# A change to a kernel

A Trainium2 kernel in Tile for eight cores. Each change is traced through the code before it is run; then its result is given, and at the end why.

## The inputs

From the reference program:

~~~python
D_MODEL = 1024
BATCH = 1
SEQ = 512
DEPTH = 2
CHUNK = 64
N_MIXERS = 2
RWKV_HEAD = 64
RWKV_HEADS = D_MODEL // RWKV_HEAD
DECAY_LORA = 64
AAA_LORA = 64
MV_LORA = 32
GATE_LORA = 160
GN_EPS = 64e-5
CONV_WIDTH = 31
FFN_CONV_WIDTH = 3
D_FF = 2816
MEM_TOKENS = 256
XATTN_HEADS = 4
XATTN_HEAD_DIM = D_MODEL // XATTN_HEADS
NORM_EPS = 1e-6
LN_EPS = 1e-5
kernel_name = 'hybrid_rwkv7_conformer_memxattn_trunk'
_drawn_inputs = setup_float32
~~~

## The kernel

This version passes the check below. Parts that the changes do not touch are left out, as marked.

~~~python
from contextlib import ExitStack
import numpy as np
import ml_dtypes
import concourse.bass as bass
from concourse import mybir
F32 = mybir.dt.float32
BF = mybir.dt.bfloat16
HF = mybir.dt.float16
FR = mybir.dt.float32r
A = mybir.AluOpType
AF = mybir.ActivationFunctionType
AX = mybir.AxisListType
C8 = ("core_a", "core_b", "hbm")
C4 = ("core_a", "core_b")
G8 = [list(range(8))]
EC = float(np.exp(-0.5))
def _dbg(*a):
    pass
def input_shard_spec():
    return {
        "mem": (None, "hbm", None),
        "rwkv_w_r": (None, None, C8),
# ... lines 23 to 59 left out
def kernel(tc, ins, outs):
    nc = tc.nc
    out = outs[0]
    V, S, P, T = nc.vector, nc.scalar, nc.gpsimd, nc.tensor
# ... lines 64 to 66 left out
    ET = mybir.EngineType
    ms_ctx = tc.manual_schedule(engines={ET.Activation, ET.SP, ET.PE, ET.DVE, ET.Pool})
    ctab = nc.inline_tensor(_const_table(), name="ctab")
    NCT = 128 * 5 + 512 + 768 + 128 + 64
    with (
        tc.tile_pool(name="cst", bufs=1) as cp,
        tc.tile_pool(name="big", bufs=3) as bigp,
        tc.tile_pool(name="wrk", bufs=1) as wp,
# ... lines 75 to 78 left out
    ):
        S.preload_act_table_set("natural_log_exp_and_others")
        def dep(inst, prev):
            tc.add_manual_dep(inst.ins, prev.ins.name,
                              mybir.DependencyInfo(mybir.DependencyClass.Sync, mybir.DependencyReason.DATA), reason="gate")
        kp_ = st_l.enter_context(tc.tile_pool(name="wkv", bufs=1))
        ap_ = st_r.enter_context(tc.tile_pool(name="pha", bufs=1, side="right"))
        def ps(nm):
            return pp.tile([128, 512], F32, tag="b", name=nm)
        def psb(nm, dt=HF):
            return pp.tile([128, 1024], dt, tag="b", name=nm)
        def ag(dst, src, pat, kw="repeat"):
            with tc.collective(replica_groups=G8, shared_outs=[dst], sems=1) as cc:
                (recv,) = cc.sems
                inc = cc.remote_dma_broadcast_einops(dst, src, remote_sem=recv, **{kw: pat})
                cc.wait_inc(recv, inc, acquire=[dst])
        def bc(ap, n):
            return ap.unsqueeze(len(ap.shape)).broadcast_to(list(ap.shape) + [n])
        sd = nc.sync.dma_start
        xt = ap_.tile([128, 4, 1024], BF, name="xt")
        xsrc = ins["x"][0].rearrange("(b p) d -> b p d", p=128)
        sd(out=xt[:, 0], in_=xsrc[0])
        CT = cp.tile([128, NCT], BF, name="CT")
# ... lines 102 to 105 left out
        BO = CT[:, 128:256]
        CENT = CT[:, 256:384]
        BOM = CT[:, 384:512]
        ONESD = CT[:, 512:640]
        MA = CT[:, 640:1152]
        LV = [CT[:, 1152 + 128 * l:1152 + 128 * (l + 1)] for l in range(6)]
        LV0T = CT[:, 1920:2048]
        I64 = CT[:, 2048:2112]
        gv = cp.tile([128, 2, 13, 4], BF, name="gv")
# ... lines 115 to 118 left out
        wk0 = ap_.tile([128, 2, 4, 128], BF, name="wk0")
        wr0 = ap_.tile([128, 2, 4, 128], BF, name="wr0")
        wv0 = ap_.tile([128, 2, 4, 128], BF, name="wv0")
        w1w = ap_.tile([128, 2, 4, 64], BF, name="w1w")
        w1a = ap_.tile([128, 2, 4, 64], BF, name="w1a")
        w1g = ap_.tile([128, 2, 4, 160], BF, name="w1g")
        def ldw(t, n):
            sd(out=t[:].rearrange("p a j c -> p a (j c)"), in_=ins[n][0].rearrange("(a p j) c -> p a (j c)", a=2, p=128))
        rows = ap_.tile([48, 128], BF, name="rows")
        V.memset(rows[:], 0.0)
        wag2 = ap_.tile([128, 3, 128], BF, name="wag2")
# ... lines 130 to 138 left out
        sd(out=rows[3:4, :], in_=ins["rwkv_k_a"][:, :])
        ldw(wv0, "rwkv_w_v")
        sd(out=rows[4:5, :], in_=ins["rwkv_ln_g"][:, :])
        sd(out=rows[5:6, :], in_=ins["rwkv_ln_b"][:, :])
# ... lines 143 to 147 left out
        def load_xw(l, pool):
            wq = pool.tile([128, 8, 256], BF, tag="wq", name="wq")
            wk = pool.tile([128, 8, 256], BF, tag="wk", name="wk")
            wv = pool.tile([128, 8, 256], BF, tag="wv", name="wv")
            wo = pool.tile([128, 2, 1024], BF, name="wo")
            h256 = (pid // 2) * 256
            def ld_q():
                for a in range(2):
                    yield sd(out=wq[:, a * 4:a * 4 + 4], in_=ins["xattn_w_q"][l, a * 512:a * 512 + 512].rearrange("(p j) e -> p j e", p=128))
            def ld_kv(t, o_):
                for a in range(2):
                    yield sd(out=t[:, a * 4:a * 4 + 4],
                             in_=ins["xattn_w_kv"][l][a * 512:a * 512 + 512, bass.ds(h256 + o_, 256)].rearrange("(p j) e -> p j e", p=128))
            def ld_o():
                yield sd(out=wo[:], in_=ins["xattn_w_o"][l].rearrange("(c p) d -> p c d", p=128))
            return (wq, wk, wv, wo), (ld_q, lambda: ld_kv(wk, 0), lambda: ld_kv(wv, 1024), ld_o)
        def run_ld(fns, gate=None):
            for fn in fns:
                for d_ in fn():
                    if gate is not None:
                        dep(d_, gate)
        def load_win(l, gate=None):
            win = rp.tile([128, 8, 2, 352], BF, tag="win", name="win")
            for a in range(2):
                for g in range(2):
                    d_ = sd(out=win[:, a * 4:a * 4 + 4, g, :],
                            in_=ins["ffn_w_in"][l][a * 512:a * 512 + 512, bass.ds(pid * 352 + g * 2816, 352)].rearrange("(p j) c -> p j c", p=128))
                    if gate is not None:
                        dep(d_, gate)
            return win
        def load_wout(l, mbs, gate=None, qs=(0, 1, 2, 3), t=None):
            ts = []
            src = ins["ffn_w_out"][l].rearrange("(r q) d -> q r d", r=8)
            for mb in mbs:
                n = min(128, 352 - mb * 128)
                if t is None or len(mbs) > 1:
                    t = rp.tile([128, 8, 1024], BF, tag=f"wout{mb}", name=f"wout{mb}")
                for q in qs:
                    d_ = sd(out=t[0:n, 2 * q:2 * q + 2], in_=src[mb * 128:mb * 128 + n, 2 * q:2 * q + 2])
                    if gate is not None:
                        dep(d_, gate)
                ts.append(t)
            return ts
        wrm = cp.tile([128, 512], BF, name="wrm")
        V.memset(wrm[:], 0.0)
        def warm(n, cols=512):
            pw_ = ps("warm")
            for _ in range(n):
                T.matmul(pw_[:, 0:cols], wrm[:, 0:128], wrm[:, 0:cols], start=True, stop=True)
        warm(10)
        eps6 = cp.tile([128, 1], F32, name="eps6")
        V.memset(eps6[:], 1e-6)
        epsgn = cp.tile([128, 1], F32, name="epsgn")
        V.memset(epsgn[:], 64e-5)
        eps5 = cp.tile([128, 1], F32, name="eps5")
        V.memset(eps5[:], 1e-5)
        b10 = cp.tile([128, 1], F32, name="b10")
        V.memset(b10[:], float(10.0 * np.log(2.0)))
        mhalf = cp.tile([128, 4], F32, name="mhalf")
        V.memset(mhalf[:], -0.5)
        one1 = cp.tile([1, 64], BF, name="one1")
        V.memset(one1[:], 1.0)
        hT = ap_.tile([128, 8, 513], HF, name="hT")
        V.memset(hT[:, :, 0:1], 0.0)
        lpay = ap_.tile([128, 3, 64], HF, name="lpay")
        V.memset(lpay[:, 2, :], 0.0)
        scm = kp_.tile([128, 8, 64], BF, name="scm")
        V.memset(scm[:], 1.0)
        V.memset(scm[:, :, 0:1], 0.0)
        PP = kp_.tile([128, 8, 65], F32, name="PP")
        V.memset(PP[:, :, 0:1], 1.0)
        MB = kp_.tile([128, 8, 128], HF, name="MB")
        V.memset(MB[:, 0:2, :], 0.0)
        BZt = kp_.tile([128, 4, 2, 2, 64], HF, name="BZt")
        KZt = kp_.tile([128, 4, 2, 2, 64], HF, name="KZt")
        GT = kp_.tile([128, 8, 2, 64], HF, name="GT")
        HH = kp_.tile([128, 8, 2, 64], F32, name="HH")
        for t in (BZt, KZt, GT, HH):
            P.memset(t[:], 0.0)
        idh = cp.tile([128, 128], HF, name="idh")
        idf = cp.tile([128, 128], F32, name="idf")
        PM = cp.tile([128, 2, 64], F32, name="PM")
        ssA = wp.tile([128, 4], F32, name="ssA")
        rsA = wp.tile([128, 4], F32, name="rsA")
        junk = wp.tile([128, 1024], BF, name="junk")
        junk2 = ap_.tile([128, 1024], BF, tag="t2k", name="junk2")
        def sq_act(b):
            S.activation(junk[:], xt[:, b], AF.Square, accum_out=ssA[:, b:b + 1])
        def sq_dve(b):
            V.scalar_tensor_tensor(junk2[:], xt[:, b], 1.0, xt[:, b], A.mult, A.mult, accum_out=ssA[:, b:b + 1])
        def rsq(b):
            S.activation(rsA[:, b:b + 1], ssA[:, b:b + 1], AF.Ln, bias=eps6[:], scale=1.0 / 1024.0)
            S.activation(rsA[:, b:b + 1], rsA[:, b:b + 1], AF.Exp, scale=-0.5)
        def scl(b):
            V.tensor_scalar(xt[:, b].bitcast(HF), xt[:, b], rsA[:, b:b + 1], None, A.mult)
        def tpo(b):
            hb = xt[:, b].bitcast(HF).rearrange("p (a f j) -> p a f j", a=2, j=4)
            tp = psb(f"tpA{b}")
            for a in range(2):
                for j in range(4):
                    kc = a * 4 + j
                    T.transpose(tp[:, kc * 128:kc * 128 + 128], hb[:, a, :, j], idh[:])
            return tp
        def evA(b, tp, cpy):
            cpy(hT[:, :, 1 + b * 128:1 + b * 128 + 128], tp[:].rearrange("p (k t) -> p k t", k=8))
        sq_act(0)
        rsq(0)
        V.tensor_copy(idh[:], ident)
        sq_dve(1)
        sq_act(2)
        rsq(1)
        rsq(2)
        scl(0)
        tp0 = tpo(0)
        sq_dve(3)
        scl(1)
        scl(2)
        evA(0, tp0, S.copy)
        rsq(3)
        S.preload_act_table_set("exp_and_others")
        warm(2)
        tp1 = tpo(1)
        scl(3)
        evA(1, tp1, S.copy)
        warm(1)
        tp2 = tpo(2)
        evA(2, tp2, V.tensor_copy)
        tp3 = tpo(3)
        gf = cp.tile([128, 2, 13, 4], F32, name="gf")
        gmu = ap_.tile([128, 2, 6, 4], F32, name="gmu")
        gm1 = ap_.tile([128, 2, 6, 4], F32, name="gm1")
        P.tensor_copy(gf[:, :, 0:2], gv[:, :, 0:2])
        P.tensor_copy(gf[:, :, 7:13], gv[:, :, 7:13])
        g0b = gf[:, :, 0:1, :].broadcast_to([128, 2, 6, 4])
        P.tensor_tensor(gmu[:], gf[:, :, 7:13], g0b, A.mult)
        P.tensor_tensor(gm1[:], g0b, gmu[:], A.subtract)
        wsc = {}
        for nm, t, mi_ in (("k", wk0, 2), ("r", wr0, 0)):
            prv = ap_.tile([128, 8, 128], HF, name=f"wp_{nm}")
            for a in range(2):
                P.tensor_tensor(prv[:, a * 4:a * 4 + 4], t[:, a], bc(gmu[:, a, mi_, :], 128), A.mult)
            for a in range(2):
                if nm != "v":
                    P.tensor_tensor(t[:, a].bitcast(HF), t[:, a], bc(gm1[:, a, mi_, :], 128), A.mult)
            wsc[nm] = (t[:].bitcast(HF).rearrange("p a j c -> p (a j) c"), prv)
        evA(3, tp3, V.tensor_copy)
        _dbg(nc, "hT", hT[:, :, 1:513])
        xw0, xl0 = load_xw(0, ap_)
        sd(out=wag2[0:64, 0, :], in_=ins["rwkv_w2"][0])
        sd(out=wag2[64:128, 0, :], in_=ins["rwkv_a2"][0])
        sd(out=xt[:, 0], in_=ins["mem"][0])
        sd(out=CT[:, 256:], in_=ctab[:, 256:])
        sd(out=xt[:, 1], in_=ins["mem_norm_g"][:].partition_broadcast(128))
        memt = xt[:, 0]
        gmem = xt[:, 1]
        def proj(nm, mid=None):
            p_ = ps(f"pj_{nm}")
            cur, prv = wsc[nm]
            for kc in range(8):
                T.matmul(p_[:], prv[:, kc, :], hT[:, kc, 0:512], start=kc == 0, stop=False)
            for kc in range(8):
                if kc == (2 if nm == "r" else 5) and mid:
                    mid()
                T.matmul(p_[:], cur[:, kc, :], hT[:, kc, 1:513], start=False, stop=kc == 7)
            return p_
        own = ap_.tile([128, 8, 65], HF, name="own")
        V.tensor_copy(own[:], hT[:, :, bass.ds(pid * 64, 65)])
        xx = ap_.tile([128, 8, 64], HF, name="xx")
        V.tensor_tensor(xx[:], own[:, :, 0:64], own[:, :, 1:65], A.subtract)
        og = ap_.tile([128, 8, 64], HF, name="og")
        mix = {nm: ap_.tile([128, 8, 64], HF, name=f"mx_{nm}") for nm in "wag"}
        for kc in range(8):
            S.activation(og[:, kc], own[:, kc, 1:65], AF.Copy, scale=gf[:, kc // 4, 0, kc % 4:kc % 4 + 1])
        for kc in range(4):
            S.activation(mix["a"][:, kc], xx[:, kc], AF.Copy, scale=gmu[:, 0, 4, kc:kc + 1])
        for nm, i, parts in (("w", 1, (0, 1)), ("g", 5, (0, 1)), ("a", 4, (1,))):
            for a in parts:
                V.tensor_tensor(mix[nm][:, a * 4:a * 4 + 4], xx[:, a * 4:a * 4 + 4], bc(gmu[:, a, i, :], 64), A.mult)
        for nm in "wga":
            V.tensor_tensor(mix[nm][:], mix[nm][:], og[:], A.add)
        pk = proj("k")
        pv_ps = psb("pv_ps", BF)
        T.transpose(pv_ps[:, 0:48], rows[:], ident[0:48, 0:48])
        pv = cp.tile([128, 48], F32, name="pv")
        V.tensor_copy(pv[:], pv_ps[:, 0:48])
        w0h = cp.tile([128, 4], F32, name="w0h")
        V.tensor_scalar(w0h[:, 2:3], pv[:, 2:3], -1.0, None, A.mult)
        V.tensor_scalar(w0h[:, 0:2], pv[:, 0:2], 0.5, None, A.mult)
        V.tensor_scalar(w0h[:, 3:4], pv[:, 3:4], 0.5, None, A.mult)
        V.tensor_copy(idf[:], ident)
        V.tensor_tensor(PM[:, 0], ident[:, 0:64], ident[:, 64:128], A.add)
        V.tensor_scalar(PM[:, 1], PM[:, 0], 1.0 / 1024.0, None, A.mult)
        V.tensor_scalar(PM[:, 0], PM[:, 0], 1.0 / 1024.0, None, A.mult)
        ka1 = cp.tile([128, 1], F32, name="ka1")
        V.tensor_scalar(ka1[:], w0h[:, 3:4], -1.0, 1.0, A.mult, A.add)
        l1a = ps("l1a")
        l1g = ps("l1g")
        for kc in range(8):
            T.matmul(l1a[0:64, 0:64], w1w[:, kc // 4, kc % 4, :], mix["w"][:, kc, :], start=kc == 0, stop=kc == 7)
        for kc in range(8):
            T.matmul(l1a[64:128, 0:64], w1a[:, kc // 4, kc % 4, :], mix["a"][:, kc, :], start=kc == 0, stop=kc == 7)
        for kc in range(8):
            T.matmul(l1g[:, 0:64], w1g[:, kc // 4, kc % 4, 0:128], mix["g"][:, kc, :], start=kc == 0, stop=kc == 7)
        for kc in range(8):
            l1i = T.matmul(l1g[0:32, 64:128], w1g[:, kc // 4, kc % 4, 128:160], mix["g"][:, kc, :], start=kc == 0, stop=kc == 7)
        sqk = kp_.tile([128, 512], BF, tag="s1", name="sqk")
        S.activation(sqk[:], pk[:], AF.Square, scale=w0h[:, 2:3])
        kkn = kp_.tile([128, 512], F32, tag="f1", name="kkn")
        ssk = ps("ssk")
        T.matmul(ssk[:], BO, sqk[:], start=True, stop=True)
        S.activation(lpay[0:64, 1, :], l1a[0:64, 0:64], AF.Tanh)
        tg = ap_.tile([128, 2, 64], F32, name="tg")
        S.activation(tg[:, 0], l1g[:, 0:64], AF.Tanh, scale=0.5)
        S.activation(tg[0:32, 1], l1g[0:32, 64:128], AF.Tanh, scale=0.5)
        S.copy(lpay[64:128, 1, :], l1a[64:128, 0:64])
        rk_ = kp_.tile([128, 512], F32, tag="f2", name="rk_")
        V.tensor_scalar(lpay[:, 0, :], tg[:, 0], 0.5, 0.5, A.mult, A.add)
        V.tensor_scalar(lpay[0:32, 2, :], tg[0:32, 1], 0.5, 0.5, A.mult, A.add)
        V.tensor_scalar(rk_[:], ssk[:], 1e-24, None, A.max)
        V.tensor_scalar(kkn[:], pk[:], w0h[:, 2:3], None, A.mult)
        lall = ap_.tile([128, 8, 3, 64], HF, name="lall")
        prv = ap_.tile([128, 8, 128], HF, name="wp_v")
        with tc.collective(replica_groups=G8, shared_outs=[lall[:]], sems=1) as cc:
            inc = cc.remote_dma_broadcast_einops(lall[:], lpay[:], remote_sem=cc.sems[0], repeat="R p c f -> S p R c f")
            for a in range(2):
                P.tensor_tensor(prv[:, a * 4:a * 4 + 4], wv0[:, a], bc(gmu[:, a, 3, :], 128), A.mult)
            cc.wait_inc(cc.sems[0], inc, acquire=[lall[:]])
        ssm = wp.tile([128, 2], F32, name="ssm")
        V.scalar_tensor_tensor(junk[:], memt, 1.0, memt, A.mult, A.mult, accum_out=ssm[:, 0:1])
        for a in range(2):
            V.tensor_tensor(wv0[:, a].bitcast(HF), wv0[:, a], bc(gm1[:, a, 3, :], 128), A.mult)
        wsc["v"] = (wv0[:].bitcast(HF).rearrange("p a j c -> p (a j) c"), prv)
        S.preload_act_table_set("natural_log_exp_and_others")
        S.activation(rk_[:], rk_[:], AF.Ln, scale=float(2.0 ** 20))
        S.activation(rk_[:], rk_[:], AF.Exp, scale=-0.5, bias=b10[:])
        S.preload_act_table_set("exp_and_others")
        k_bf = kp_.tile([128, 512], HF, tag="s4", name="k_bf")
        an = kp_.tile([128, 512], HF, name="an")
        V.tensor_tensor(an[:], kkn[:], rk_[:], A.mult)
        V.tensor_scalar(ssm[:, 1:2], ssm[:, 0:1], 1.0 / 1024.0, 1e-6, A.mult, A.add)
        P.tensor_tensor(ssm[:, 0:1], ssm[:, 1:2], mhalf[:, 0:1], A.pow)
        mb_ = ap_.tile([128, 2, 128, 4], HF, tag="t2k", name="mb_")
        mbf = mb_[:].rearrange("p a f j -> p (a f j)")
        zw = ps("zw")
        za = ps("za")
        zwi = []
        def zwa():
            zwi.append(T.matmul(zw[:], wag2[0:64, 0, :], lall[0:64, :, 1, :], start=True, stop=True))
            T.matmul(za[:], wag2[64:128, 0, :], lall[64:128, :, 1, :], start=True, stop=True)
        pr = proj("r", zwa)
        r_bf = kp_.tile([128, 512], HF, name="r_bf")
        sd(out=wag2[:, 1, :], in_=ins["rwkv_g2"][0, 0:128])
        sd(out=wag2[0:32, 2, :], in_=ins["rwkv_g2"][0, 128:160])
        run_ld(xl0[0:1], l1i)
        run_ld(xl0[1:4], zwi[0])
        for a in range(2):
            sd(out=gv[:, a, 2:4], in_=ins["norm_xattn_g"][:, a * 512:a * 512 + 512].rearrange("l (p j) -> p l j", p=128))
        xown = cp.tile([128, 512], BF, name="xown")
        for a in range(2):
            sd(out=xown[a * 64:a * 64 + 64, :], in_=ins["x"][0][bass.ds(pid * 64, 64), a * 512:a * 512 + 512])
        w_o = bigp.tile([128, 8, 1024], BF, tag="big", name="w_o")
        for q in range(4):
            sd(out=w_o[:, 2 * q:2 * q + 2], in_=ins["rwkv_w_o"][0].rearrange("(r p) d -> p r d", p=128)[:, 2 * q:2 * q + 2])
        gown = cp.tile([128, 4, 512], BF, name="gown")
        for i, g_ in enumerate((ins["norm_ffn_g"][0], ins["norm_mix_g"][1], ins["norm_ffn_g"][1], ins["final_norm_g"])):
            for a in range(2):
                sd(out=gown[a * 64:a * 64 + 64, i, :], in_=g_[a * 512:a * 512 + 512].partition_broadcast(64))
        fdr = wp.tile([12, 352], BF, name="fdr")
        for l in range(2):
            for g in range(2):
                sd(out=fdr[l * 6 + g * 3:l * 6 + g * 3 + 3, :],
                   in_=ins["ffn_dw"][l][:, bass.ds(pid * 352 + g * 2816, 352)])
        lgb = cp.tile([128, 2, 8], BF, name="lgb")
        sd(out=lgb[:, 0], in_=ins["conv_ln_g"][0].rearrange("(r p) -> p r", p=128))
        sd(out=lgb[:, 1], in_=ins["conv_ln_b"][0].rearrange("(r p) -> p r", p=128))
        tw = kp_.tile([128, 512], F32, tag="f1", name="tw")
        S.activation(tw[:], zw[:], AF.Tanh, bias=w0h[:, 0:1], scale=0.5)
        ta = kp_.tile([128, 512], HF, tag="s5", name="ta")
        S.activation(ta[:], za[:], AF.Tanh, bias=w0h[:, 1:2], scale=0.5)
        S.copy(k_bf[:], pk[:])
        S.copy(r_bf[:], pr[:])
        V.tensor_scalar(tw[:], tw[:], -0.5 * EC, -0.5 * EC, A.mult, A.add)
        L = kp_.tile([128, 512], F32, tag="f2", name="L")
        V.tensor_tensor_scan(L[:], scm[:].rearrange("p c t -> p (c t)"), tw[:], 0.0, A.mult, A.add)
        c3 = lambda ap: ap.rearrange("p (c t) -> p c t", c=8)
        Pinv = kp_.tile([128, 512], F32, name="Pinv")
        S.activation(PP[:, :, 1:65], c3(L[:]), AF.Exp)
        S.activation(Pinv[:], L[:], AF.Exp, scale=-1.0)
        PC = PP[:, :, 64:65]
        _dbg(nc, "P", PP[:, :, 1:65])
        an_a = kp_.tile([128, 512], HF, tag="s3", name="an_a")
        V.tensor_scalar(an_a[:], ta[:], -0.5, -0.5, A.mult, A.add)
        bvec = kp_.tile([128, 512], HF, tag="s2", name="bvec")
        V.tensor_tensor(bvec[:], an[:], an_a[:], A.mult)
        bt = kp_.tile([128, 512], FR, name="bt")
        kt = kp_.tile([128, 512], FR, name="kt")
        AR = kp_.tile([128, 4, 2, 128], FR, name="AR")
        q4 = lambda ap: ap.rearrange("p (c q) t -> p c q t", c=4)
        arv = lambda i: AR[:, :, i, :].rearrange("p c (q t) -> p c q t", q=2)
        fac = kp_.tile([128, 512], HF, tag="s1", name="fac")
        P.tensor_scalar(fac[:], ta[:], w0h[:, 3:4], ka1[:], A.mult, A.add)
        kp = kp_.tile([128, 512], HF, tag="kp", name="kp")
        P.tensor_tensor(kp[:], k_bf[:], fac[:], A.mult)
        P.tensor_tensor(arv(1), q4(c3(r_bf[:])), q4(PP[:, :, 1:65]), A.mult)
        V.tensor_tensor(arv(0), q4(c3(an[:])), q4(PP[:, :, 0:64]), A.mult)
        V.tensor_tensor(bt[:], bvec[:], Pinv[:], A.mult)
        P.tensor_tensor(kt[:], kp[:], Pinv[:], A.mult)
        V.scalar_tensor_tensor(mbf, memt, ssm[:, 0:1], gmem, A.mult, A.mult)
        v_bf = kp_.tile([128, 512], HF, name="v_bf")
        bh = kp_.tile([128, 512], HF, tag="s5", name="bh")
        kh = kp_.tile([128, 512], HF, name="kh")
        rkp = kp_.tile([128, 512], HF, name="rkp")
        dPC = kp_.tile([128, 8, 64], HF, name="dPC")
        g_bf = kp_.tile([128, 512], HF, name="g_bf")
        def xpre_q(l, xw, copy=True):
            wq = xw[0]
            wqT = wp.tile([128, 2, 8, 128], BF, name="wqT")
            fs = []
            for ec in range(2):
                tq = psb(f"tq{l}{ec}", BF)
                for kc in range(8):
                    T.transpose(tq[:, kc * 128:kc * 128 + 128], wq[:, kc, ec * 128:ec * 128 + 128], ident)
                fs.append(lambda ec=ec, tq=tq: S.copy(wqT[:, ec].rearrange("p k t -> p (k t)"), tq[:]))
                if copy:
                    fs[-1]()
            return wqT if copy else (wqT, fs)
        def xpre_kv(l, xw, parts=((0, 0), (0, 1), (1, 0), (1, 1)), pkv=None):
            if pkv is None:
                pkv = ps(f"pkv{l}")
            for i, ec in parts:
                for kc in range(8):
                    T.matmul(pkv[:, (2 * i + ec) * 128:(2 * i + ec) * 128 + 128], xw[1 + i][:, kc, ec * 128:ec * 128 + 128],
                             memT[:, kc, :], start=kc == 0, stop=kc == 7)
            if (1, 1) not in parts:
                return pkv
            kvT = wp.tile([128, 4, 128], HF, name="kvT")
            S.copy(kvT[:].rearrange("p c m -> p (c m)"), pkv[:])
            return kvT
        def xpre_a(l, wqT, kvT, parts=(0, 1), Ao=None, dve=False):
            if Ao is None:
                Ao = wp.tile([128, 8, 128], HF, name="Ao")
            for a in parts:
                pA = ps(f"pA{l}{a}")
                for j in range(4):
                    kc = a * 4 + j
                    for ec in range(2):
                        T.matmul(pA[:, j * 128:j * 128 + 128], wqT[:, ec, kc, :], kvT[:, ec, :], start=ec == 0, stop=ec == 1)
                if dve:
                    V.tensor_tensor(Ao[:, a * 4:a * 4 + 4], pA[:].rearrange("p (j m) -> p j m", j=4), bc(gx[:, a, l, :], 128), A.mult)
                    continue
                for j in range(4):
                    S.activation(Ao[:, a * 4 + j], pA[:, j * 128:j * 128 + 128], AF.Copy, scale=gx[:, a, l, j:j + 1])
            return Ao
        def xpre_b(l, xw, kvT):
            wo = xw[3]
            Bo = wp.tile([128, 1024], HF, name="Bo")
            for a in range(2):
                pB = ps(f"pB{l}{a}")
                for ec in range(2):
                    T.matmul(pB[:], kvT[:, 2 + ec, :], wo[:, ec, a * 512:a * 512 + 512], start=ec == 0, stop=ec == 1)
                S.copy(Bo[:, a * 512:a * 512 + 512], pB[:])
            return Bo
        AB = kp_.tile([128, 2, 4, 2, 128], HF, name="AB")
        AK = kp_.tile([128, 2, 4, 2, 128], HF, name="AK")
        AZt = kp_.tile([128, 4, 2, 2, 64], HF, name="AZt")
        Vt = kp_.tile([128, 4, 2, 64], HF, name="Vt")
        m4 = MA.rearrange("p (c a t) -> p c a t", c=2, a=2)
        def amat_mm(g, src):
            pb2 = [ps(f"a{g}{h}") for h in range(2)]
            for c in (2 * g, 2 * g + 1):
                for h in range(2):
                    hs = slice(h * 64, h * 64 + 64)
                    T.matmul(pb2[h][:, (c % 2) * 256:(c % 2) * 256 + 256], src[hs, c * 128:c * 128 + 128],
                             AR[hs, c].rearrange("p a t -> p (a t)"), start=True, stop=True)
            return [p_[:].rearrange("p (c a t) -> p c a t", c=2, a=2) for p_ in pb2]
        aktmp = [kp_.tile([128, 2, 2, 128], F32, tag="aktmp", bufs=2, name="aktmp")[:] for _ in range(2)]
        aktmp += [w_[:, 4 * b:4 * b + 4].bitcast(F32).rearrange("p k e -> p (k e)").rearrange("p (c a t) -> p c a t", c=2, a=2)
                  for w_ in xw0[0:2] for b in range(2)]
        def amat_k(g):
            p4 = amat_mm(g, kt)
            for h in range(2):
                t_ = aktmp[2 + 2 * g + h]
                S.copy(t_, p4[h])
                P.tensor_tensor(AK[:, h, 2 * g:2 * g + 2], t_, m4, A.mult)
        pab, pnm = [], []
        def b_products():
            pab.extend(amat_mm(g, bt) for g in range(2))
            pnm.extend(ps(f"pnm{h}") for h in range(2))
            for h in range(2):
                hs = slice(h * 64, h * 64 + 64)
                for c in range(4):
                    T.matmul(pnm[h][:, c * 128:c * 128 + 128], AR[hs, c, 0, :], bt[hs, c * 128:c * 128 + 128], start=True, stop=True)
        pvv = proj("v", b_products)
        for h in range(2):
            for g in range(2):
                V.tensor_tensor(AB[:, h, 2 * g:2 * g + 2, 0, :], pab[g][h][:, :, 0, :], m4[:, :, 0, :], A.mult)
        abt = []
        for g in range(2):
            t_ = aktmp[g]
            for h in range(2):
                S.copy(t_[:, h], pab[g][h][:, :, 1, :])
            abt.append(t_)
        S.copy(v_bf[:], pvv[:])
        BR = cp.tile([128, 128], BF, name="BR")
        V.tensor_scalar(BR[:], BO, pv[:, 7:8], None, A.mult)
        t1 = ps("t1")
        for c in range(4):
            T.transpose(t1[:, c * 128:c * 128 + 128], AR[:, c, 0, :].bitcast(F32), idf[:])
        S.copy(AZt[:, :, :, 0, :].rearrange("p c h j -> p (c h) j"), t1[:].rearrange("p (m j) -> p m j", m=8))
        wqT0 = xpre_q(0, xw0, False)
        wqT0[1][0]()
        TT = [kp_.tile([128, 4, 128], HF, name=f"TT{g}") for g in range(2)]
        TD = [kp_.tile([128, 4, 128], HF, name=f"TD{g}") for g in range(2)]
        WW = [kp_.tile([128, 4, 128], HF, name=f"WW{g}") for g in range(2)]
        mb4 = lambda m: m.unsqueeze(1).broadcast_to([128, 4, 128])
        fl = lambda t: t.rearrange("p i t -> p (i t)")
        def mm_w(g, l):
            pw = ps(f"pw{l}{g}")
            for i in range(4):
                T.matmul(pw[:, i * 128:i * 128 + 128], AB[:, g, i, 0, :], TT[g][:, i, :], start=True, stop=True)
            return pw
        def ev_w(g, l, pw, dst):
            V.tensor_tensor(dst[g][:], pw[:].rearrange("p (i t) -> p i t", i=4), mb4(LV[l]), A.mult)
        for g in range(2):
            P.tensor_tensor(TD[g][:], AB[:, g, :, 0, :], mb4(LV0T), A.mult)
            P.tensor_tensor(TD[g][:], TD[g][:], mb4(ident), A.add)
        P.tensor_tensor(c3(bh[:]), c3(bt[:].bitcast(F32)), PC.broadcast_to([128, 8, 64]), A.mult)
        P.tensor_tensor(c3(kh[:]), c3(kt[:].bitcast(F32)), PC.broadcast_to([128, 8, 64]), A.mult)
        for g in range(2):
            ev_w(g, 0, pnm[g], TT)
            V.tensor_tensor(TT[g][:], TT[g][:], mb4(ident), A.add)
        gx = cp.tile([128, 2, 2, 4], F32, name="gx")
        P.tensor_scalar(gx[:], gv[:, :, 2:4], 1.0 / 16.0, None, A.mult)
        pws = [mm_w(0, 1)]
        memT = wp.tile([128, 8, 128], HF, name="memT")
        tpm = psb("tpM")
        for a in range(2):
            for j in range(4):
                kc = a * 4 + j
                T.transpose(tpm[:, kc * 128:kc * 128 + 128], mb_[:, a, :, j], idh[:])
        S.copy(memT[:].rearrange("p k m -> p (k m)"), tpm[:])
        wqT0[1][1]()
        pws.append(mm_w(1, 1))
        t2 = psb("t2")
        for c in range(4):
            T.transpose(t2[:, c * 128:c * 128 + 128], v_bf[:, c * 128:c * 128 + 128], idh[:])
        for g in range(2):
            ev_w(g, 1, pws[g], WW)
        side = {}
        def s_a(a, dve=False):
            side["Ao"] = xpre_a(0, wqT0[0], side["kv"], (a,), side.get("Ao"), dve)
        def s_b():
            side["Bo"] = xpre_b(0, xw0, side["kv"])
        def s_t(src, dst, nm, cpy=S.copy):
            t_ = psb(nm)
            for c in range(4):
                T.transpose(t_[:, c * 128:c * 128 + 128], src[:, c * 128:c * 128 + 128], idh[:])
            for q in range(2):
                qs = slice(q * 64, q * 64 + 64)
                cpy(dst[qs, :, :, q, :].rearrange("p c h j -> p (c h) j"), t_[qs, 0:512].rearrange("p (m j) -> p m j", m=8))
        def s_z():
            pz = ps("pz")
            for c in range(4):
                for h in range(2):
                    m = 2 * c + h
                    T.matmul(pz[:, m * 64:m * 64 + 64], AK[:, h, c, 0, :], Vt[:, c, h, :], start=True, stop=True)
            S.copy(AZt[:, :, :, 1, :].rearrange("p c h j -> p (c h) j"), pz[:].rearrange("p (m j) -> p m j", m=8))
        def s_p():
            for g in range(2):
                for h in range(2):
                    P.tensor_tensor(AB[:, h, 2 * g:2 * g + 2, 1, :], abt[g][:, h], m4[:, :, 1, :], A.mult)
            P.tensor_tensor(dPC[:], I64.unsqueeze(1).broadcast_to([128, 8, 64]), PC.broadcast_to([128, 8, 64]), A.mult)
            P.tensor_tensor(rkp[:], r_bf[:], kp[:], A.mult)
        def s_kv(part):
            side["kv"] = xpre_kv(0, xw0, (part,), side.get("kv"))
        def s_v():
            S.copy(Vt[:].rearrange("p c h j -> p (c h j)"), t2[:, 0:512])
# ... lines 625 to 629 left out
        def s_g():
            zg = ps("zg")
            T.matmul(zg[:], wag2[:, 1, :], lall[:, :, 0, :], start=True, stop=False)
            T.matmul(zg[:], wag2[:, 2, :], lall[:, :, 2, :], start=False, stop=True)
            return lambda: S.copy(g_bf[:], zg[:])
        def u_t(g, l):
            if l == 5:
                return
            pt = ps(f"pt{l}{g}")
            for i in range(4):
                T.matmul(pt[:, i * 128:i * 128 + 128], TD[g][:, i, :], WW[g][:, i, :], start=True, stop=True)
            V.tensor_tensor(fl(TT[g][:]), pt[:], fl(TT[g][:]), A.add)
        def u_d(g, l):
            pd = ps(f"pd{l}{g}")
            for i in range(4):
                sl = pd[:, i * 128:i * 128 + 128]
                T.matmul(sl, WW[g][:, i, :], TD[g][:, i, :], start=True, stop=False)
                T.matmul(sl, ident, TD[g][:, i, :], start=False, stop=True)
            S.copy(fl(TD[g][:]), pd[:])
        def u_w(g, l):
            if l < 5:
                ev_w(g, l + 1, mm_w(g, l + 1), WW)
# ... lines 652 to 666 left out
        rp = st_r.enter_context(tc.tile_pool(name="wo", bufs=1, side="right", reuse_waits="tile"))
        win0 = load_win(0)
        wout0 = load_wout(0, (0,))
        bon = kp_.tile([128, 512], HF, tag="s3", name="bon")
        lgt = kp_.tile([128, 512], HF, tag="s4", name="lgt")
        TATV = kp_.tile([128, 4, 2, 2, 64], HF, name="TATV")
# ... lines 673 to 681 left out
        Aall = bigp.tile([128, 8, 8, 128], HF, tag="big", name="Aall")
        Ball = bigp.tile([128, 8, 1024], HF, tag="big", name="Ball")
        AB0 = (Aall, Ball)
        yT = wp.tile([128, 8, 64], HF, name="yT")
# ... lines 686 to 697 left out
        HS = [slice(0, 64), slice(64, 128)]
# ... lines 699 to 716 left out
        def step(c, mid=None):
            pm = ps(f"pm{c}")
            i_ = T.matmul(pm[:, 0:128], GT[:, c].rearrange("p h j -> p (h j)"), MB[:, c, :], start=True, stop=True)
            if c == 1:
                wout0.extend(load_wout(0, (1,), i_, (0,)))
            if mid:
                mid()
            V.tensor_tensor(MB[:, c + 1, :], pm[:, 0:128], HH[:, c].rearrange("p h j -> p (h j)"), A.add)
        pbon = ps("pbon")
        T.matmul(pbon[:], BR[:], rkp[:], start=True, stop=True)
        bnt = kp_.tile([128, 512], HF, tag="s5", name="bnt")
        S.copy(bnt[:], pbon[:])
        step(1)
        R2 = kp_.tile([128, 512], HF, name="R2")
# ... lines 731 to 736 left out
        y0 = kp_.tile([128, 512], F32, tag="f2", name="y0")
        S.copy(y0[:], py0[:])
        S.preload_act_table_set("natural_log_exp_and_others")
        yo = wp.tile([128, 8, 64], HF, name="yo")
        yof = yo[:].rearrange("p c t -> p (c t)")
        pyh, pch, rg, yb = {}, {}, {}, {}
        ybt = kp_.tile([128, 512], HF, tag="s1", name="ybt")
        sqt = kp_.tile([128, 512], BF, tag="s2", name="sqt")
        rgt = kp_.tile([128, 512], F32, tag="f1", name="rgt")
        ynt = kp_.tile([128, 512], HF, tag="kp", name="ynt")
        HQ = [slice(0, 256), slice(256, 512)]
        def y_mm(q):
            pyh[q] = ps(f"py{q}")
            for c in range(4):
                ck = 4 * q + c
                T.matmul(pyh[q][:, c * 64:c * 64 + 64], MB[:, ck, :], R2[:, ck * 64:ck * 64 + 64], start=True, stop=True)
        def y_b(q):
            yb[q] = ybt[:, HQ[q]]
            V.tensor_tensor(yb[q], pyh[q][:, 0:256], y0[:, q * 256:q * 256 + 256], A.add)
            pch[q] = ps(f"pc{q}")
            T.matmul(pch[q][:, 0:256], CENT, yb[q], start=True, stop=True)
        def y_v(q):
            sq_ = sqt[:, HQ[q]]
            V.tensor_tensor(ynt[:, HQ[q]], pch[q][:, 0:256], lgt[:, HQ[q]], A.mult)
            pv_ = ps(f"pvar{q}")
            T.matmul(pv_[:, 0:256], BOM, sq_, start=True, stop=True)
            rg[q] = rgt[:, HQ[q]]
            S.activation(rg[q], pv_[:, 0:256], AF.Ln, bias=epsgn[:])
            S.activation(rg[q], rg[q], AF.Exp, scale=-0.5)
        def y_o(q):
            qs = slice(q * 256, q * 256 + 256)
            yn = ynt[:, HQ[q]]
            V.tensor_tensor(yn, yn, rg[q], A.mult)
            V.tensor_tensor(yof[:, qs], yn, bon[:, qs], A.add)
        pBs = [ps(f"pB0{a}") for a in range(2)]
        Bo = wp.tile([128, 1024], HF, name="Bo")
        def b_mm(a, ec):
            T.matmul(pBs[a][:], side["kv"][:, 2 + ec, :], xw0[3][:, ec, a * 512:a * 512 + 512], start=ec == 0, stop=ec == 1)
# ... lines 775 to 798 left out
        xres = cp.tile([128, 512], F32, name="xres")
        onesf = cp.tile([128, 128], F32, name="onesf")
        P.memset(onesf[:], 1.0)
        def sumsq(tag):
            ss = wp.tile([128, 1], F32, name="ss")
            S.activation(junk[:, 0:512], xres[:], AF.Square, accum_out=ss[:])
            return ss
        def rs_own(tag, ss):
            pss = ps(f"pss{tag}")
            T.matmul(pss[:, 0:1], PM[:].rearrange("p a t -> p (a t)"), ss[:], start=True, stop=True)
            rs = wp.tile([128, 1], F32, name="rs")
            S.activation(rs[:], pss[:, 0:1], AF.Ln, bias=eps6[:])
            S.activation(rs[:], rs[:], AF.Exp, scale=-0.5)
            return rs
        def tok_mm(p_, lhs_list, rhs_fn, extra=None):
            n = len(lhs_list)
            for i, l_ in enumerate(lhs_list):
                for a in range(2):
                    T.matmul(p_[a * 64:a * 64 + 64, :], l_(a), rhs_fn(i, a), start=i == 0, stop=(i == n - 1) and extra is None)
            if extra is not None:
                for a in range(2):
                    T.matmul(p_[a * 64:a * 64 + 64, :], extra[0], extra[1](a), start=False, stop=True)
        def xpose4(src_fn, nm, dt=HF):
            tp = psb(nm, dt)
            for j in range(4):
                T.transpose(tp[:, j * 128:j * 128 + 128], src_fn(j), ident if dt == BF else idh[:])
            return tp[:, 0:512].rearrange("p (j q) -> p j q", j=4)
        def xattn(l, AB_):
            Aall, Ball = AB_
            xT = []
            xhi = lt.tile([128, 128, 4], BF, name="xb0")
            xlo = lt.tile([128, 128, 4], BF, name="xb1")
# ... lines 831 to 834 left out
            for i in range(2):
                xT.append(lt.tile([128, 4, 128], BF, name=f"xT{i}"))
# ... lines 837 to 850 left out
            mx = [lt.tile([128, 1], F32, name=f"mx{h_}") for h_ in H2]
            nb = [lt.tile([128, 1], F32, name=f"nb{h_}") for h_ in H2]
            sm = [lt.tile([128, 1], F32, name=f"sm{h_}") for h_ in H2]
            pe = [lt.tile([128, 256], HF, name=f"pe{h_}") for h_ in H2]
            pT = [lt.tile([128, 2, 128], HF, name=f"pT{h_}") for h_ in H2]
            po = ps(f"po{l}")
            rl = [0, 1, 4, 5, 2, 3, 6, 7]
            def pv_mm(h_):
                for i in range(4 * h_, 4 * h_ + 4):
                    r = rl[i]
                    for a in range(2):
                        T.matmul(po[a * 64:a * 64 + 64, :], pT[h_][:, r % 2, (r // 4) * 64:(r // 4) * 64 + 64],
                                 Ball[:, r, a * 512:a * 512 + 512], start=i == 0, stop=i == 7)
# ... lines 864 to 880 left out
        def norm_gather(tag, gi, late=None):
            ss = sumsq(tag)
            xb = lt.tile([128, 128, 4], BF, name="xb0")
            V.tensor_tensor(xb[:].rearrange("p f j -> p (f j)"), xres[:], gown[:, gi, :], A.mult)
            dg = lt.tile([128, 64], F32, name="dg")
# ... lines 886 to 889 left out
            rsT = lt.tile([128, 64], F32, name="rsT")
            S.activation(rsT[:], prs[:, 0:64], AF.Ln, bias=eps6[:])
            S.activation(rsT[:], rsT[:], AF.Exp, scale=-0.5)
            hTo = lt.tile([128, 2, 4, 64], HF, name="hTo")
            V.tensor_tensor(hTo[:].rearrange("p a j t -> p j a t"), tp.rearrange("p j (a t) -> p j a t", a=2),
                            rsT[:].unsqueeze(1).unsqueeze(1).broadcast_to([128, 4, 2, 64]), A.mult)
            hA = lt.tile([128, 8, 8, 64], HF, tag="hA", name="hA")
# ... lines 897 to 900 left out
            def cast(i, s_, **kw):
                return cc.remote_dma_broadcast_einops(ds[i], s_, remote_sem=cc.sems[i], **(kw or dict(repeat="R p f -> S p R f")))
            def wait(i, n):
                cc.wait_inc(cc.sems[i], n, acquire=[ds[i]])
# ... lines 905 to 911 left out
        fdw = cp.tile([128, 3, 12], F32, name="fdw")
# ... lines 913 to 919 left out
        def ffn(l, win, wout, hA, mid):
            NB = [128, 128, 96]
            us = [lt.tile([128, 8, 64], HF, tag="fu", bufs=3, name="u") for _ in NB]
            uts = [lt.tile([128, 8, 64], HF, tag="uT", bufs=3, name="uT") for _ in NB]
            P.memset(us[2][96:128], 0.0)
            w_ = lambda mb, g, k: fdw[0:NB[mb], mb, l * 6 + g * 3 + k:l * 6 + g * 3 + k + 1]
            def up_mm(p_, mb, g, hs):
                for kc in range(8):
                    mm = T.matmul(p_, win[:, kc, g, mb * 128:mb * 128 + NB[mb]], hs(kc), start=kc == 0, stop=kc == 7)
                    if mb == 0 and g == 0 and kc == 0:
                        mid(0, mm)
            def taps(acc, p_, mb, g):
                n, m = NB[mb], acc.shape[1]
                V.scalar_tensor_tensor(acc[0:n, 1:], p_[0:n, 0:m - 1], w_(mb, g, 1), acc[0:n, 1:], A.mult, A.add)
                V.scalar_tensor_tensor(acc[0:n, 2:], p_[0:n, 0:m - 2], w_(mb, g, 0), acc[0:n, 2:], A.mult, A.add)
            with tc.collective(replica_groups=G8, shared_outs=[t[:] for t in uts], sems=3) as cc:
                inc = {}
                def send(mb):
                    inc[mb] = cc.remote_dma_broadcast_einops(uts[mb][:], us[mb][:], remote_sem=cc.sems[mb], rearrange="R p S f -> S p R f")
                def recv(mb):
                    cc.wait_inc(cc.sems[mb], inc[mb], acquire=[uts[mb][:]])
                for mb in range(3):
                    n = NB[mb]
                    cv = []
                    for g in range(2 if mb < 2 else 1):
                        p_ = ps(f"fi{l}{mb}{g}")
                        up_mm(p_[0:n, :], mb, g, lambda kc: hA[:, :, kc, :])
                        acc = lt.tile([128, 512], F32, tag="facc", bufs=3, name="acc")
# ... lines 948 to 950 left out
                    sg = lt.tile([128, 512], F32, tag="fsg", bufs=2, name="sg")
# ... lines 952 to 957 left out
                aq = [lt.tile([128, 256], F32, tag=f"facq{q}", name="acc") for q in range(2)]
# ... lines 959 to 994 left out
        lt = st_l.enter_context(tc.tile_pool(name="late", bufs=1, reuse_waits="tile"))
# ... lines 996 to 1004 left out
        xw1, xl1 = load_xw(1, lt)
        run_ld(xl1, gi)
        load_wout(0, (1,), gi, (1, 2, 3), wout0[1])
        cwi = lt.tile([128, 8, 2, 128], BF, name="cwi")
# ... lines 1009 to 1014 left out
        bout = lt.tile([1, 1024], BF, tag="wv", name="bout")
        sd(out=bout[:], in_=ins["conv_b_out"][:, :])
        cwo = bigp.tile([128, 8, 1024], BF, tag="big", name="cwo")
        side1 = {}
        def mid0(i, g0):
            if i == 0:
                wout0.extend(load_wout(0, (2,), g0))
                for a in range(2):
                    for g in range(2):
                        dep(sd(out=cwi[:, a * 4:a * 4 + 4, g, :],
                               in_=ins["conv_w_in"][0][a * 512:a * 512 + 512, bass.ds(pid * 128 + g * 1024, 128)].rearrange("(p j) c -> p j c", p=128)), g0)
                return
            for q in range(4):
                dep(sd(out=cwo[:, 2 * q:2 * q + 2], in_=ins["conv_w_out"][0].rearrange("(r p) d -> p r d", p=128)[:, 2 * q:2 * q + 2]), g0)
# ... lines 1029 to 1031 left out
        Aall1 = bigp.tile([128, 8, 8, 128], HF, tag="big", name="Aall")
        Ball1 = bigp.tile([128, 8, 1024], HF, tag="big", name="Ball")
        AB1 = (Aall1, Ball1)
        ucT = lt.tile([128, 8, 64], HF, name="ucT")
# ... lines 1036 to 1042 left out
        NPE = 24
        diag = lt.tile([128, NPE, 128], BF, name="diag")
        dwb = cp.tile([128, 32], BF, name="dwb")
        V.tensor_copy(dwb[:, 0:31], pv[:, 10:41])
        for j in range(0, NPE, 8):
            n = min(8, NPE - j)
            V.tensor_tensor(diag[:, j:j + n, :], ident.unsqueeze(1).broadcast_to([128, n, 128]), bc(dwb[:, j:j + n], 128), A.mult)
        lgx = lt.tile([128, 2, 8, 64], HF, tag="wq", name="lgx")
        for i in range(2):
            V.tensor_copy(lgx[:, i], bc(lgb[:, i], 64))
        warm(8)
        sig = lt.tile([128, 512], F32, name="sig")
        up = lt.tile([128, 542], HF, name="up")
        V.memset(up[:, 0:30], 0.0)
        cacc = lt.tile([128, 512], F32, tag="fsg", bufs=2, name="cacc")
        uc = lt.tile([128, 8, 64], HF, name="uc")
        ucf = uc[:].rearrange("p c t -> p (c t)")
        CQ = [slice(0, 256), slice(256, 512)]
        cps = {}
        def c_in(q):
            for g in (1, 0):
                p_ = cps[g] = ps(f"ci{g}{q}")
                for kc in range(8):
                    T.matmul(p_[:, 0:256], cwi[:, kc, g, :], hA[:, 4 * q:4 * q + 4, kc, :], start=kc == 0, stop=kc == 7)
            S.activation(sig[:, CQ[q]], cps[1][:, 0:256], AF.Sigmoid, bias=pv[:, 9:10])
            V.scalar_tensor_tensor(up[:, 30 + q * 256:286 + q * 256], cps[0][:, 0:256], pv[:, 8:9], sig[:, CQ[q]], A.add, A.mult)
        def c_tap(q, js):
            for j in js:
                src, sc = up[:, j + q * 256:j + q * 256 + 256], pv[:, 10 + j:11 + j]
                if j == NPE:
                    V.tensor_scalar(cacc[:, CQ[q]], src, sc, pv[:, 6:7], A.mult, A.add)
                else:
                    V.scalar_tensor_tensor(cacc[:, CQ[q]], src, sc, cacc[:, CQ[q]], A.mult, A.add)
        pdw = {}
        def c_pe(q):
            pdw[q] = ps(f"pdw{q}")
            for j in range(NPE):
                m_ = T.matmul(pdw[q][:, 0:256], diag[:, j, :], up[:, j + q * 256:j + q * 256 + 256], start=j == 0, stop=j == NPE - 1)
                if q == 0 and j == 0:
                    side1["win"] = load_win(1, m_)
# ... lines 1083 to 1104 left out
        xc = lt.tile([128, 8, 64], HF, name="xc")
        V.tensor_tensor(xc[:], ucT[:], pmn[:, 0:64].unsqueeze(1).broadcast_to([128, 8, 64]), A.subtract)
        sqc = lt.tile([128, 8, 64], HF, name="sqc")
# ... lines 1108 to 1112 left out
        rln = lt.tile([128, 64], F32, name="rln")
        S.activation(rln[:], pvr[:, 0:64], AF.Ln, bias=eps5[:])
        rlh = lt.tile([128, 64], HF, name="rlh")
# ... lines 1116 to 1118 left out
        scv = lt.tile([128, 8, 64], HF, name="scv")
# ... lines 1120 to 1140 left out
        fo = lt.tile([128, 512], BF, name="fo")
        fall = [lt.tile([128, 8, 256], BF, tag=("wq", "wk")[q], name=f"fall{q}") for q in range(2)]
# ... lines 1143 to 1155 left out
~~~

## The check

Each version is built for the chip and then run in the instruction-level simulator with its race detector on. The run must end, and the outputs must be finite and agree with the reference within bounds. A version can fail by a data race, a semaphore race, a deadlock, NaN or inf, wrong values, a read of memory that it has not written, or a refusal by the build. The simulator fills memory that was never written with NaN and refuses most reads of bytes that still belong to an earlier tile. Tile gives a tile its slot at its first write; tiles of one tag take their slots in the order in which the code first writes them, while other ready work may be reordered; a deadlock over slots is found when the kernel is built.

## Change 1, to the kernel above

~~~diff
--- before.py
+++ after.py
@@ -374,6 +374,8 @@
             cc.wait_inc(cc.sems[0], inc, acquire=[lall[:]])
         ssm = wp.tile([128, 2], F32, name="ssm")
         V.scalar_tensor_tensor(junk[:], memt, 1.0, memt, A.mult, A.mult, accum_out=ssm[:, 0:1])
+        an = kp_.tile([128, 512], HF, name="an")
+        V.tensor_tensor(an[:], kkn[:], rk_[:], A.mult)
         for a in range(2):
             V.tensor_tensor(wv0[:, a].bitcast(HF), wv0[:, a], bc(gm1[:, a, 3, :], 128), A.mult)
         wsc["v"] = (wv0[:].bitcast(HF).rearrange("p a j c -> p (a j) c"), prv)
@@ -382,8 +384,6 @@
         S.activation(rk_[:], rk_[:], AF.Exp, scale=-0.5, bias=b10[:])
         S.preload_act_table_set("exp_and_others")
         k_bf = kp_.tile([128, 512], HF, tag="s4", name="k_bf")
-        an = kp_.tile([128, 512], HF, name="an")
-        V.tensor_tensor(an[:], kkn[:], rk_[:], A.mult)
         V.tensor_scalar(ssm[:, 1:2], ssm[:, 0:1], 1.0 / 1024.0, 1e-6, A.mult, A.add)
         P.tensor_tensor(ssm[:, 0:1], ssm[:, 1:2], mhalf[:, 0:1], A.pow)
         mb_ = ap_.tile([128, 2, 128, 4], HF, tag="t2k", name="mb_")
@@ -398,8 +398,7 @@
         r_bf = kp_.tile([128, 512], HF, name="r_bf")
         sd(out=wag2[:, 1, :], in_=ins["rwkv_g2"][0, 0:128])
         sd(out=wag2[0:32, 2, :], in_=ins["rwkv_g2"][0, 128:160])
-        run_ld(xl0[0:1], l1i)
-        run_ld(xl0[1:4], zwi[0])
+        run_ld(xl0, zwi[0])
         for a in range(2):
             sd(out=gv[:, a, 2:4], in_=ins["norm_xattn_g"][:, a * 512:a * 512 + 512].rearrange("l (p j) -> p l j", p=128))
         xown = cp.tile([128, 512], BF, name="xown")
~~~

### Trace

1. The diff, hunk by hunk.
 - Hunk 1 adds `an = kp_.tile([128, 512], HF, name="an")` and `V.tensor_tensor(an[:], kkn[:], rk_[:], A.mult)` after the `ssm` sum of squares and before the two in-place `wv0` multiplies. Buffers: `an` (own tag, 1 KiB per partition), `kkn` (tag f1), `rk_` (tag f2).
 - Hunk 2 removes the same two lines from after the `Ln`/`Exp` pair on `rk_`.
 - Hunk 3 replaces `run_ld(xl0[0:1], l1i)` and `run_ld(xl0[1:4], zwi[0])` by `run_ld(xl0, zwi[0])`. It touches the DMA loads of `wq`, `wk`, `wv`, `wo` and their gates.

2. Hunk 1, writers of `rk_` in program order. First `V.tensor_scalar(rk_[:], ssk[:], 1e-24, None, A.max)`: `rk_` holds max(sum of squares, 1e-24). Then, in the new text, the multiply into `an`. Only after it come `S.activation(rk_[:], rk_[:], AF.Ln, scale=float(2.0 ** 20))` and `S.activation(rk_[:], rk_[:], AF.Exp, scale=-0.5, bias=b10[:])`.

3. What the pair computes: exp(-0.5·ln(2^20·s) + 10·ln 2) = 2^-10·s^-0.5·2^10 = s^-0.5. Before the change, `an` = kk/sqrt(s), a normalised key. After it, `an` = kk·s.

4. Could the tracked dependencies still make the multiply see the later value? Tile derives read-after-write and write-after-read from the traced order. The multiply is traced before the `Ln`, so it depends on the `max` write, and the `Ln` must wait for the multiply's read. The read therefore gets s on every schedule. No race: `rk_` is ordered in both directions, and `kkn` was written by the preceding `V.tensor_scalar(kkn[:], pk[:], ...)`.

5. Does the value matter downstream? `an` feeds `bvec` = an·an_a and `arv(0)` = an·PP, then `bt`, `AB`, `TT`, the chunk inverses and the state steps. For a head of 64 channels, s is the sum of 64 squares of the scaled key. kk/sqrt(s) has unit norm per head; kk·s has norm s^1.5. They agree only where s = 1. Nothing printed later rescales `an`, and the exponentiated `rk_` now has no printed reader. The error is a factor s^1.5 per token and head, entering squared through the product of `AR[..0]` and `bt`.

6. Can it become non-finite first? `an` is HF, with a largest finite value of 65504. If s were about 10, components would be about 10 at most times 3; if s were about 64, components about 1 times 64 and norm about 512. Then the products in `AB` scale as norm squared, roughly 2.6e5 for s = 64, beyond HF, and the `TT`/`TD` doubling with `l` up to 5 raises such matrices to high powers. If s is below 1, the terms shrink and everything stays finite with wrong values. The magnitude of s depends on `rwkv_w_r`-style weight scales, the key scale row and the drawn inputs, none printed beyond `_drawn_inputs = setup_float32`. With s above a few units, repeated squaring of a 64-step strictly triangular matrix in HF could overflow to inf, and inf times a zero mask gives NaN. This remains open between wrong finite values and NaN.

7. Weighing that: the input is a normalised `hT` of unit-variance entries over 1024 channels, times `gmu`/`gm1` mixing. With weights of variance 1/1024, key entries are near 0.5 to 1 and s is some tens. `bt` and `AR` would then be of norm above 100, the entries of `AB` above 1e4, and the products WW·TD overflow HF. With weights drawn at 0.02, key variance is about 0.4 times the mixing factor, s still about 10 to 25; norm about 30 to 125, `AB` entries up to about 1e3 to 1e4 off the diagonal, and squaring them over 64 steps exceeds 65504.

8. Hunk 3: `xl0` is `(ld_q, ld_kv wk, ld_kv wv, ld_o)`; slices [0:1] and [1:4] together are all four, so every byte still loads. `wq` loads now follow `zwi[0]`, the first matmul of `zwa`, traced within `proj("r", zwa)` before this line. That matmul needs `wag2` and `lall`, neither of which needs `wq`. First reader of `wq` is `xpre_q(0, xw0, False)`, later in order and tracked. No cycle; only a later start. `l1i` loses its printed use, harmless.

9. Slot and space: `an` has a tag of its own in `kp_`, so an earlier first write reorders no shared tag. The operands are SBUF, one HF output and two F32 inputs, all starting at partition 0, legal on the Vector engine.

10. The fault is certain on every schedule: `an` is multiplied by s before the reciprocal root exists. The forecast is failure, with non-finite values through the HF doubling chain likelier than finite wrong ones, though the undisplayed input scale keeps the second close behind.

Verdict before the run: it produces NaN or inf (chance of passing: 2 in 100).

### Result

The version produced NaN or inf.

~~~text
concourse.bass_interp.WorkerFailure: Worker process crashed during simulation: 1 (exit code 1), 2 (exit code 1), 3 (exit code 1), 4 (exit code 1), 5 (exit code 1), 6 (exit code 1), 7 (exit code 1), 8 (exit code 1)
Worker 1 raised bass_rust.NonfiniteError: WW0_610 has 63 nonfinite elements, 0.384521484375%
(The other workers' errors are in this exception's `raised`, and on stderr.)
~~~

## Why change 1 failed

Another version passed the same check. Against the failing version:

~~~diff
--- before.py
+++ after.py
@@ -374,14 +374,14 @@
             cc.wait_inc(cc.sems[0], inc, acquire=[lall[:]])
         ssm = wp.tile([128, 2], F32, name="ssm")
         V.scalar_tensor_tensor(junk[:], memt, 1.0, memt, A.mult, A.mult, accum_out=ssm[:, 0:1])
+        wsc["v"] = (wv0[:].bitcast(HF).rearrange("p a j c -> p (a j) c"), prv)
+        S.preload_act_table_set("natural_log_exp_and_others")
+        S.activation(rk_[:], rk_[:], AF.Ln, scale=float(2.0 ** 20))
+        S.activation(rk_[:], rk_[:], AF.Exp, scale=-0.5, bias=b10[:])
         an = kp_.tile([128, 512], HF, name="an")
         V.tensor_tensor(an[:], kkn[:], rk_[:], A.mult)
         for a in range(2):
             V.tensor_tensor(wv0[:, a].bitcast(HF), wv0[:, a], bc(gm1[:, a, 3, :], 128), A.mult)
-        wsc["v"] = (wv0[:].bitcast(HF).rearrange("p a j c -> p (a j) c"), prv)
-        S.preload_act_table_set("natural_log_exp_and_others")
-        S.activation(rk_[:], rk_[:], AF.Ln, scale=float(2.0 ** 20))
-        S.activation(rk_[:], rk_[:], AF.Exp, scale=-0.5, bias=b10[:])
         S.preload_act_table_set("exp_and_others")
         k_bf = kp_.tile([128, 512], HF, tag="s4", name="k_bf")
         V.tensor_scalar(ssm[:, 1:2], ssm[:, 0:1], 1.0 / 1024.0, 1e-6, A.mult, A.add)
~~~

The deciding rule comes from the code: `rk_` is rewritten in place, so its meaning depends on traced position. At the moved `V.tensor_tensor(an[:], kkn[:], rk_[:], A.mult)` it still holds max(s, 1e-24) from `V.tensor_scalar(rk_[:], ssk[:], 1e-24, None, A.max)`; the `Ln` and `Exp` activations come after it. Tile's dependencies keep that order, so `an` is kk·s, not kk·s^-0.5, too large by s^1.5.

`an` feeds `arv(0)` and, through `bvec`, `bt`; their products fill `AB` and `TT`. `ev_w` stores masked products in HF `WW`, and each level multiplies further. The message's 63 elements at 0.384521484375% give 16384 = 128·128, one `WW[g][:, i, :]` matmul operand of group 0, likely an overflow of HF's 65504. Which level is not named.

The repair traces both activations before the multiply, which restores the reciprocal root; this cures the arithmetic. Moving the `wsc["v"]` line and the `wv0` multiplies is incidental.

On a chip the harm would be the same kind, since the printed arithmetic is wrong on every schedule: an unnormalised key gives wrong or non-finite output (not run).

The trace in hindsight. The cause was found. Steps 2 to 4 decided it: traced order makes the multiply read the raw sum.

Step 7 is false in its first case: entries "near 0.5 to 1" give s of 16 to 64, so s^1.5 is 64 to 512, not "above 100" throughout, and its square starts at 4096, not "above 1e4". That step also guessed at input scales that are not printed, and the 64-channel sum rests on the left-out `_const_table`. The squaring that steps 6 and 7 speak of is not in the printed code: each level multiplies `AB` by `TT`, masks the product into `WW` and multiplies that by `TD`.

The result settles step 6's doubt: values do become non-finite, though the message does not say where the range was first left. The regated `run_ld(xl0, zwi[0])` stands in the passing version, so step 8's closing holds.

To carry over. When a consumer of a tile updated in place is moved, list that tile's writers in traced order and work out which value the read now gets; Tile orders the accesses faithfully even when the value is the wrong one.
